# A change to a kernel

A Trainium2 kernel in raw Bass. Each change is traced through the code before it is run; then its result is given, and at the end why.

## The inputs

From the reference program:

~~~python
D_MODEL = 1024
BATCH = 1
SEQ = 256
DEPTH = 2
HEAD_DIM = 64
HEADS_A = 8
VDIM_A = 2 * HEAD_DIM
WIDTH_A = HEADS_A * VDIM_A
DILATED_GROUPS = ((128, 1), (512, 4), (2048, 16))
N_GROUPS_B = 3
HEADS_PER_GROUP_B = 4
HEADS_B = N_GROUPS_B * HEADS_PER_GROUP_B
WIDTH_B = HEADS_PER_GROUP_B * HEAD_DIM
D_FF = 4 * D_MODEL
ROPE_THETA = 500000.0
ROT_FRACTION = 4
Q_BLOCK = 128
EPS = 1e-6
NEG_INF = -1e30
Q_A_COLS = HEADS_A * 2 * HEAD_DIM
K_A_COLS = HEADS_A * 2 * HEAD_DIM
V_A_COLS = HEADS_A * VDIM_A
QKV_B_COLS = HEADS_B * HEAD_DIM
GATE_COLS = 2 * D_MODEL
IN_COLS = Q_A_COLS + K_A_COLS + V_A_COLS + 3 * QKV_B_COLS + GATE_COLS
IN_SPLITS = (
    Q_A_COLS,
    Q_A_COLS + K_A_COLS,
    Q_A_COLS + K_A_COLS + V_A_COLS,
    Q_A_COLS + K_A_COLS + V_A_COLS + QKV_B_COLS,
    Q_A_COLS + K_A_COLS + V_A_COLS + 2 * QKV_B_COLS,
    Q_A_COLS + K_A_COLS + V_A_COLS + 3 * QKV_B_COLS,
)
DEPTH_2 = 1
CTX_LEN = 256
GRID_W = 64
HY_WIDTH = 512
HY_BANDS = 16
def setup_inputs(seed=0):
    out = dict(first_inputs(seed))
    for name, value in second_inputs(seed + 1).items():
        if name != "x":
            out[name + "_2"] = value
    return out
def setup_inputs(seed=0):
    import zlib
    import numpy as np
    out = dict(_drawn_inputs(seed))
    spreads = {}
    factors = {'norm_mix_g': 6.361,
     'qk_gain_a': 8.0,
     'lambda_a': 5.119,
     'subln_g_a': 4.854,
     'qk_gain_b': 8.0,
     'gate_bias': 8.0,
     'norm2_post_2': 4.232,
     'hy_conv_b_2': 33.172,
     'hy_ffn_b1_2': 24.168,
     'hy_ffn_b2_2': 30.2,
     'hy_freq_2': 64.0,
     'rw_w_up_2': 2.823,
     'rw_ln_g_2': 50.43,
     'rw_ln_b_2': 200.0,
     'norm1_pre_2': 3.863,
     'norm1_post_2': 6.365,
     'hy_ffn_w1_2': 8.0,
     'hy_ffn_w2_2': 8.0,
     'hy_ffn_w3_2': 8.0,
     'rw_a0_2': 4.477,
     'rw_r_k_2': 2.817,
     'rw_k_k_2': 3.422}
    for name, (base, spread) in spreads.items():
        noise = np.random.default_rng([zlib.crc32(name.encode()), seed]).standard_normal(out[name].shape)
        drawn = base * np.exp(spread * noise) if base else spread * noise
        out[name] = jnp.asarray(drawn.astype(out[name].dtype))
    for name, factor in factors.items():
        out[name] = (out[name] * factor).astype(out[name].dtype)
    return out
~~~

## The kernel

This version passes the check below. Parts that the changes do not touch are left out, as marked.

~~~python
from contextlib import ExitStack
import numpy as np
import concourse.bass as bass
from concourse import mybir
F32 = mybir.dt.float32
I32 = mybir.dt.int32
ALU = mybir.AluOpType
ACT = mybir.ActivationFunctionType
AX = mybir.AxisListType
P = 128
D = 1024
KT = D // P
SEQ = 256
# ... lines 14 to 21 left out
HY_W = 512
# ... lines 23 to 25 left out
N_EXP = 16
D_EXP = 2048
CAP = 32
CT = 4
# ... lines 30 to 41 left out
def vector_columns():
    cols, at = {}, 0
    def add(name, n):
        nonlocal at
        cols[name] = (at, n)
        at += n
# ... lines 48 to 51 left out
    for name, n in (("c", 8), ("c_lat", 8), ("c_ctx", 8), ("mod_b", 48), ("norm1_pre", 8), ("norm1_post", 8),
                    ("norm2_pre", 8), ("norm2_post", 8), ("conv_w0", 12), ("conv_w1", 12), ("conv_w2", 12),
                    ("conv_b", 12), ("hy_bias", 4), ("mu0", 14), ("mu1", 14), ("w0", 8), ("a0", 8), ("k_k", 4),
# ... lines 55 to 59 left out
C_IDENT, C_MEAN64, C_MEAN1024, C_MEAN128, C_ROT = 0, 128, 256, 384, 512
C_UP, C_LOW, C_UPI, C_LOWI, C_ONES, C_OFF = 640, 768, 896, 1024, 1152, 1280
C_LATE = C_UP
C_EIGHTS, C_PICK, C_UNIT = C_OFF + 3 * 128, C_OFF + 4 * 128, C_OFF + 5 * 128
# ... lines 64 to 69 stand in the diff
    c[:, C_IDENT:C_IDENT + P] = np.eye(P)
    c[:, C_MEAN64:C_MEAN64 + P] = (i[:, None] // 64 == i[None] // 64) / 64.0
    c[:, C_MEAN1024:C_MEAN1024 + P] = 1.0 / 1024
    c[:, C_MEAN128:C_MEAN128 + P] = 1.0 / 128
    for base in (0, 64):
        for d in range(8):
            c[base + d + 8, C_ROT + base + d] = -1.0
            c[base + d, C_ROT + base + d + 8] = 1.0
# ... lines 78 to 90 left out
    for qt in range(TT):
        gap = np.abs(qt * P + i[:, None] - k[None])
        for g, dil in enumerate((1, 4, 16)):
            ok = (gap % dil == 0) & (gap <= 64 * dil)
            at = C_MASKB + qt * 768 + g * SEQ
            c[:, at:at + SEQ] = np.where(ok, 0.0, NEG)
    return c
def solve_constants():
# ... lines 99 to 105 stand in the diff
    return np.concatenate([(f(a) * (f(1) - s) + f(b) * s).astype(f), np.array([b], f)]).astype(f)
def hyena_constants():
    n = 2 * SEQ
    t = np.arange(SEQ)
    def rows(time, keep):
# ... lines 111 to 113 left out
        return np.concatenate([re, im], 1) * keep[:, None]
    fwd = np.concatenate([rows(t, np.ones(SEQ)), rows(n - t, (t > 0) * 1.0)], 0)
# ... lines 116 to 118 left out
    inv = np.concatenate([re, im], 0)
    t32 = linspace32(0, 1, SEQ)
    deltas = np.abs(linspace32(np.log(1e-2) / 1.5, np.log(1e-2) / 0.3, HY_W))
    window = np.exp(-(t32[:, None] * deltas[None]).astype(np.float64))
    bands = linspace32(1e-4, 15, 16)
    arg = ((bands[None] * (np.float32(2 * np.pi / SEQ) * np.arange(SEQ, dtype=np.float32))[:, None])
           .astype(np.float32).astype(np.float64))
    feat = np.concatenate([t32[:, None], np.cos(arg), -np.sin(arg)], 1).T
# ... lines 127 to 147 left out
    def cols(name, array, l, c0, c1, rows=D, step=512):
# ... lines 149 to 189 left out
def tiled_weights(arrays):
    tiled = {}
    for key, name, l, r0, rows, c0, w in weight_chunks():
        if name is None:
            continue
# ... lines 195 to 203 left out
def rwkv_steps():
    yield "rw", 4
    yield "rw", 5
    yield "lora", 0
    yield "rw", 6
    yield "rw", 7
    yield "scan", 0
    yield "centre", 0
    yield "mix", "ctx", 4
    yield "mix", "ctx", 6
# ... lines 214 to 229 stand in the diff
        if new:
# ... lines 231 to 238 stand in the diff
            yield "S0", q, 0
            yield "BK", q, 0
# ... lines 241 to 246 left out
        if new:
            yield "spread", g, 0
# ... lines 249 to 253 left out
        if new:
            yield "spread", g, 1
        if old:
            yield "U0", q, 1
        if old:
            yield "U", q, 1
# ... lines 260 to 265 stand in the diff
            if q >= 2:
                yield "Y", q, 1
# ... lines 268 to 272 left out
        if n == 2:
            yield "kraw", 1
        yield "AK", g, 0
        yield "AK", g, 1
        for lev in range(3, 6):
            for tile in range(4):
# ... lines 279 to 284 stand in the diff
                    yield "mix", "lat", 10
            if n == 2:
                if lev == 3:
# ... lines 288 to 295 stand in the diff
            elif ahead:
                yield ("exp", "km", "mul")[lev - 3], n
            if g >= 2 and lev in (3, 4):
                yield ("RB" if lev == 3 else "RK"), g, 0
# ... lines 300 to 309 stand in the diff
            yield "XT6", g, ci
    yield "S0", 3, 0
# ... lines 312 to 328 left out
class Jobs:
    def __init__(self):
        self.order, self.at, self.count, self.last_job_of_chunk = [], {}, {"v": 0, "s": 0}, {}
        self.row, self.before = {}, []
        add = self.add
# ... lines 334 to 403 left out
    def add(self, key, engine, chunks=()):
        n = len(self.order)
        self.at[key] = (n, engine, self.count[engine])
        self.count[engine] += 1
        self.order.append(key)
        for c in chunks:
            self.last_job_of_chunk[c] = n
# ... lines 411 to 416 left out
        self.before = now
# ... lines 418 to 432 left out
    def second_block(self):
        add = self.add
        add(("fH", 0), "s")
        add(("norm", "lat", 0), "s")
# ... lines 437 to 450 left out
        for ct in range(CT):
            add(("iy", ct), "v")
        for what, g, *at in rwkv_steps():
            if what == "vt":
# ... lines 455 to 465 stand in the diff
                    add((what, g, *at, par), "v")
            elif what == "U0":
# ... lines 468 to 472 left out
            elif what == "rw":
# ... lines 474 to 483 left out
            elif what in ("spread", "widen"):
# ... lines 485 to 503 left out
        for half in range(2):
# ... lines 505 to 540 left out
A_QK, A_VA, A_VB, A_GATES, A_OA, A_OB, A_WORK = 0, 7168, 9216, 10752, 14848, 16896, 17920
# ... lines 542 to 546 left out
R_ZL, R_ZC, R_LORA, R_GUP, R_RAWC, R_RAW = 0, 3584, 5888, 6912, 17664, 19986
R_RAWR, R_Y, R_KMS = 22566, 3584, 4608
R_KK, R_VT, R_A, R_LD, R_C, R_SET, R_BKT, R_U = 7424, 8448, 10496, 11520, 12544, 13568, 21760, 23808
R_SQ, R_ROOT, R_YOUT = 13568, 14592, 19200
E_GATES, E_MIX, E_G, E_MX, E_WORK, E_ROUTER, E_SLOTS, E_SL, E_AFF = 10496, 4096, 6144, 7424, 9472, 11776, 11904, 11936, 12448
# ... lines 552 to 554 left out
def build(nc, t, out):
# ... lines 556 to 570 left out
        earlier = [m for m in range(max(0, n - EXPERT_SLOTS - 2), n) if slot_of(m) == slot_of(n)]
        return earlier[-1] if earlier else None
    with ExitStack() as ctx:
        def sb(name, shape, dt=F32):
            return ctx.enter_context(nc.sbuf_tensor(name, shape, dt))
        def sem(name):
            return ctx.enter_context(nc.semaphore(name))
# ... lines 578 to 581 left out
        cst = sb("cst", [P, NCONST])
# ... lines 583 to 591 left out
        bank = [ctx.enter_context(nc.psum_tensor(f"bank{n}", [P, 512], F32)) for n in range(BANKS)]
        def ar(at, *shape, parts=slice(0, P)):
            n = int(np.prod(shape))
            v = arena[parts, at:at + n]
            if len(shape) == 1:
                return v
            names = " ".join(f"d{i}" for i in range(len(shape)))
            return v.rearrange(f"p ({names}) -> p {names}", **{f"d{i}": s for i, s in enumerate(shape) if i})
# ... lines 600 to 603 left out
        def const(at, n=P):
            return cst[:, at:at + n]
        eps = col("eps")
        stack = cols_of("stack")
        ident, mean64, mean1024 = const(C_IDENT), const(C_MEAN64), const(C_MEAN1024)
# ... lines 609 to 617 left out
        def wide(v, n):
# ... lines 619 to 622 left out
        bank_full = sem("bank_full")
# ... lines 624 to 647 left out
        lora_loaded, router_loaded = sem("lora_loaded"), sem("router_loaded")
        pads_zeroed, conv_done = sem("pads_zeroed"), sem("conv_done")
        filter_angle, filter_sin, abs_ready = sem("filter_angle"), sem("filter_sin"), sem("abs_ready")
# ... lines 651 to 656 stand in the diff
        bonus_in, y_done, y_squared, gate_in, yrw_ready = (sem("bonus_in"), sem("y_done"), sem("y_squared"),
                                                           sem("gate_in"), sem("yrw_ready"))
        x_mid = sem("x_mid")
# ... lines 660 to 664 left out
        def filled(eng, key, turns=0):
            n = jobs.at[key][0]
            eng.wait_ge(bank_full, n + 1 + turns * EXPERT_JOBS)
            return bank[n % BANKS]
        def emptied(eng, key, turns=0):
            _, e, k = jobs.at[key]
            eng.wait_ge(freed[e], k + 1 + turns * EXPERT_EMPTIED[e])
# ... lines 672 to 689 left out
        def slot_view(key):
            n = chunk_at[key]
            _, _, _, _, rows, _, w = chunks[n]
# ... lines 693 to 702 left out
        def chunk_source(n):
            key, name, l, _, rows, c0, w = chunks[n]
# ... lines 705 to 707 left out
        def slot_rows(key):
            n = chunk_at[key]
            _, _, _, _, rows, _, w = chunks[n]
# ... lines 711 to 714 left out
        def group(g):
            return SEQS[g // 2], g % 2
# ... lines 717 to 719 left out
        def mixed_tile(s, name):
            at = {"r": 0, "k": 4, "v": 8, "lora": 12, "lg": 13}[name]
            return (R_ZL + SEQ * at) if s == "lat" else (R_ZC + SEQ * (at - 4))
# ... lines 723 to 729 left out
        def held(k, at, n=512):
# ... lines 731 to 759 left out
        picked, solved, term = (rope[:, 0, 0:P], rope[:, 0, P:2 * P], rope[:, 1, 0:P])
# ... lines 761 to 766 left out
        block = ctx.enter_context(nc.Block())
        def second_pool(pool, chain):
            g = nc.gpsimd
            def g_add(to, other):
                return nc.gpsimd.tensor_tensor(to, to, other, ALU.add)
# ... lines 772 to 778 stand in the diff
            pool.dma_start(ar(B_W2, 64, parts=slice(0, 64)), t["ffn_w2"]).then_inc(filter_loaded, 16)
            pool.dma_start(ar(B_W3, 1024, parts=slice(0, 64)), t["ffn_w3"]).then_inc(filter_loaded, 16)
            pool.dma_start(ar(B_FEAT, SEQ, parts=slice(0, 33)), t["feat"]).then_inc(filter_loaded, 16)
# ... lines 782 to 785 left out
            lora = ar(R_LORA, 2, HY_W)
            pool.dma_start(lora[0:64], t["lora_w"].rearrange("d p n -> p d n")).then_inc(lora_loaded, 16)
            pool.dma_start(lora[64:128], t["lora_a"].rearrange("d p n -> p d n")).then_inc(lora_loaded, 16)
            pool.dma_start(ar(R_GUP, HY_W), t["lora_g"]).then_inc(lora_loaded, 16)
# ... lines 790 to 793 left out
            pool.wait_ge(h_ready, H_BEFORE[norm_number("lat", 0)] + 8)
# ... lines 795 to 799 left out
            for what, g, *at in rwkv_steps():
                if what != "NT":
                    continue
                for par in range(2):
                    tile = 2 * at[0] + par
                    emptied(pool, ("NT", g, at[0], par))
                    g_mask(xt_of(g, tile), mt_of(tile), rep(const(C_EIGHTS), 4)).then_inc(inverse_begun, 1)
                if at[0] == 1:
                    pool.wait_ge(inverse_begun, 4 * (g + 1))
                    for tile in range(4):
                        g_add(mt_of(tile), rep(ident, 4)).then_inc(unit_added, 1)
# ... lines 811 to 817 left out
            nc.gpsimd.tensor_tensor(ar(E_DIAG, KT, P), rep(ident, KT), wide(amp[:, 4, :], P), ALU.mult).then_inc(diag_ready, 1)
        def second_scalar(act, chain, free, norm, shifted):
            sc = nc.scalar
# ... lines 821 to 853 left out
            def gates(i):
                b = filled(act, ("gates2", i))
                free(sc.activation(ar(E_GATES + 512 * i, 512), b[:, :], ACT.Sigmoid), ("gates2", i))
            act.wait_ge(lora_mixed, 1)
            for s in SEQS:
                lw = ar(mixed_tile(s, "lora"), SEQ, parts=slice(0, 64))
                sc.activation(lw, lw, ACT.Tanh).then_inc(tanh_ready, 1)
            for what, g, *at in rwkv_steps():
                if what == "rw":
# ... lines 863 to 865 left out
                elif what == "ksq":
                    act.wait_ge(kk_raw, g + 1)
                    filled(act, ("S", 0, 1) if g else ("iy", 3))
                    sc.activation(ar(R_SQ, 1024), ar(R_KK, 1024), ACT.Square).then_inc(kk_squared, 1)
                elif what == "vt":
                    act.wait_ge(product_ready, 1)
# ... lines 872 to 886 stand in the diff
                                last = sc.activation(ar(to + SEQ * ct, SEQ), b[:, SEQ * i:SEQ * i + SEQ], ACT.Sigmoid,
                                                     bias=col(bias, 4 * d + ct))
                            free(last, (half, g, hf))
                elif what == "exp":
                    s, d = group(g)
                    act.wait_ge(decay_sums, g + 1)
                    act.wait_ge(kk_ready, g // 2 + 1)
# ... lines 894 to 896 left out
                    c, dm = ar(R_C, 1024), ar(R_LD, 1024)
                    at_in, bt_in, rt_in = ((dm, 1.0), (c, -1.0), (c, 1.0)) if d == 0 else ((c, -1.0), (dm, 1.0), (dm, -1.0))
                    sc.activation(ar(operand(g, "AT"), 1024), at_in[0], ACT.Exp, scale=at_in[1])
                    sc.activation(ar(operand(g, "BT"), 1024), bt_in[0], ACT.Exp, scale=bt_in[1])
                    if s == "lat":
                        sc.activation(ar(operand(g, "RT"), 1024), rt_in[0], ACT.Exp, scale=rt_in[1])
                    sc.activation(stat[:, 34 + 8 * d:42 + 8 * d], stat[:, 0:8], ACT.Exp).then_inc(decay_exp, 1)
                elif what == "BK":
                    for i, half in enumerate(("bT", "kT")):
# ... lines 906 to 926 left out
            lg = ar(mixed_tile("lat", "lg"), SEQ)
            sc.activation(lg, lg, ACT.Sigmoid).then_inc(gate_in, 1)
            act.wait_ge(y_done, 1)
            sc.activation(ar(R_SQ, 1024), ar(R_Y, 1024), ACT.Square).then_inc(y_squared, 1)
# ... lines 931 to 937 left out
            for i in range(4):
                b = filled(act, ("wo2", i))
                sc.activation(ar(E_WORK + 512 * i, 512), b[:, :], ACT.Square).then_inc(wo2_squared, 1)
# ... lines 941 to 943 left out
            for i in range(4):
                act.wait_ge(x_mid, i + 1)
                sc.activation(ar(E_WORK, KT, SEQ)[:, 2 * i:2 * i + 2], xT[:, 2 * i:2 * i + 2], ACT.Square).then_inc(mid_squared, 1)
# ... lines 947 to 990 left out
            def gate(k0, q, more):
                b = filled(act, ("eu", k0, q), more)
                sc.activation(ar(E_SL + 128 * q, 128), b[:, 0:128], ACT.Silu).then_inc(silu_ready, 1)
# ... lines 994 to 1007 left out
            for tt in range(TT):
                act.wait_ge(out_summed, tt + 1)
                sc.activation(stat[:, 26 + tt:27 + tt], stat[:, 24 + tt:25 + tt], ACT.Sqrt, bias=eps, scale=1.0 / D).then_inc(out_root, 1)
        def second_vector(dve, chain, free, norm):
# ... lines 1012 to 1016 left out
            for i in range(6):
# ... lines 1018 to 1029 left out
                dve.sem_inc(conv_done, 1)
# ... lines 1031 to 1036 left out
            def mix(s, tiles):
# ... lines 1038 to 1043 left out
                emptied(dve, ("rw", tiles[-1]))
# ... lines 1045 to 1069 left out
            dve.sem_inc(product_ready, 1)
            mix("ctx", [12])
            mix("lat", [12, 13])
            dve.sem_inc(lora_mixed, 1)
            y = ar(B_YHY, CT, SEQ)
            for ct in range(CT):
                b = filled(dve, ("iy", ct))
                free(v.tensor_scalar(y[:, ct], b[:, 0:SEQ], stat[:, 60 + ct:61 + ct], None, ALU.mult), ("iy", ct))
            emptied(dve, ("iy", 3))
            for ct in range(CT):
                last = v.scalar_tensor_tensor(out=y[:, ct], in0=z[:, ct], scalar=col("hy_bias", ct), in1=y[:, ct],
# ... lines 1081 to 1084 left out
            mix("lat", [0, 1, 2, 3])
            kk = ar(R_KK, CT, SEQ)
            ld, c_, a_ = ar(R_LD, 1024), ar(R_C, 1024), ar(R_A, 1024)
            for what, g, *at in rwkv_steps():
# ... lines 1089 to 1095 stand in the diff
                        last = v.tensor_scalar(kk[:, ct], k_[:, ct], col("k_k", ct), None, ALU.mult)
                    last.then_inc(kk_raw, 1)
                elif what == "mix":
                    mix(g, [at[0], at[0] + 1])
# ... lines 1100 to 1111 stand in the diff
                    for i in range(8):
                        last = v.tensor_tensor_scan(out=c_[:, i * P:(i + 1) * P], data0=const(C_ONES),
                                                    data1=ld[:, i * P:(i + 1) * P], initial=0.0, op0=ALU.mult, op1=ALU.add)
                    chain(last)
                elif what == "centre":
                    chain(v.tensor_scalar(stat[:, 0:8], rows(c_, P)[:, :, P - 1], 0.5, None, ALU.mult))
                    chain(v.tensor_tensor(rows(c_, P), rows(c_, P), wide(stat[:, 0:8], P), ALU.subtract))
                    v.tensor_tensor(ld, c_, ld, ALU.subtract).then_inc(decay_sums, 1)
                elif what == "km":
                    dve.wait_ge(decay_exp, g + 1)
                    km = ar(R_C, CT, SEQ)
                    for ct in range(CT):
                        last = v.tensor_scalar(km[:, ct], ar(R_A, CT, SEQ)[:, ct], col("k_a", ct), stat[:, 30 + ct:31 + ct],
                                               ALU.mult, ALU.add)
                    chain(last)
                    v.tensor_tensor(a_, a_, ar(R_KK, 1024), ALU.mult)
                    chain(v.tensor_tensor(km, km, ar(mixed_tile(s, "k"), CT, SEQ), ALU.mult))
                elif what == "mul":
                    at_, bt, kt_, rt = (ar(operand(g, x), 1024) for x in ("AT", "BT", "KT", "RT"))
                    v.tensor_tensor(kt_, bt, c_, ALU.mult)
                    if s == "lat":
# ... lines 1133 to 1141 left out
                elif what in ("NT", "AK", "RB", "RK"):
                    for par in range(2):
                        tile, key = 2 * at[0] + par, (what, g, *at, par)
                        to = mt_of(tile) if what == "NT" else score_of(what, tile)
# ... lines 1146 to 1150 left out
                elif what == "spread":
# ... lines 1152 to 1156 left out
                    for i, k in enumerate(order):
                        later = slice(k + 1, 8) if d == 0 else slice(0, k)
                        n = later.stop - later.start
                        part = term[:, 0:16 * n].rearrange("p (a b) -> p a b", b=n)
# ... lines 1161 to 1182 left out
                elif what == "S0":
                    cc, _ = chunk_tokens(g, at[0])
# ... lines 1185 to 1188 left out
                    v.tensor_tensor(state_in, state(d), wide(end_decay(g, cc), 64), ALU.mult).then_inc(state_scaled, 1)
                elif what == "Y":
                    _, tok = chunk_tokens(g, at[0])
                    for par in range(2):
                        part, key = slice(64 * par, 64 * par + 64), (what, g, *at, par)
# ... lines 1194 to 1200 left out
                elif what == "S":
                    cc, _ = chunk_tokens(g, at[0])
# ... lines 1203 to 1206 left out
                    v.tensor_tensor(state(d), state(d), wide(end_decay(g, cc), 64), ALU.mult).then_inc(state_done, 1)
            kms, r_, v_ = ar(R_KMS, CT, SEQ), ar(mixed_tile("lat", "r"), CT, SEQ), ar(mixed_tile("lat", "v"), CT, SEQ)
# ... lines 1209 to 1221 left out
            dve.sem_inc(y_done, 1)
# ... lines 1223 to 1229 left out
            for hf in range(2):
# ... lines 1231 to 1234 left out
                dve.sem_inc(yrw_ready, 1)
            emptied(dve, ("gates2", 7))
            for j in range(8):
# ... lines 1238 to 1244 left out
                dve.sem_inc(gated, 1)
# ... lines 1246 to 1264 left out
            v.tensor_tensor(aff, aff, wide(stat[:, 4:6], N_EXP), ALU.mult).then_inc(aff_ready, 1)
# ... lines 1266 to 1367 left out
        def second_tensor(pe, start, finish, chunk, product, four_sums, turn, columns, norm, normed, done):
# ... lines 1369 to 1384 left out
            h_of = normed("lat", 0)
# ... lines 1386 to 1390 left out
            for tt in range(TT):
                b = start(("zt", tt))
                pe.wait_ge(z_ready, 1)
                for ct in range(CT):
                    mm = turn(b[:, ct * P:(ct + 1) * P], ar(B_Z, CT, SEQ)[:, ct, tt * P:(tt + 1) * P])
# ... lines 1396 to 1404 left out
            for ct in range(CT):
                b = start(("iy", ct))
# ... lines 1407 to 1412 stand in the diff
                return [start((name, g, ci, par), par) for par in range(2)]
            def gates(i):
                w = chunk(("gates2", 0, i // 2))
                columns(("gates2", i), w, (2 * (i % 2), 2 * (i % 2) + 1), lambda k: hT[:, 0, k], KT)
            for what, g, *at in rwkv_steps():
                if what == "rw":
                    raw(g)
                    continue
                if what == "gates2":
                    gates(g)
                    continue
                if what == "mix":
                    continue
                s, d = group(g)
                ops = [ar(operand(g, x), CT, SEQ) for x in ("AT", "BT", "KT", "RT")]
                if what == "vt":
                    pe.wait_ge(value_mixed, g + 1)
                    vz = ar(mixed_tile(SEQS[g], "v"), CT, SEQ)
                    for tt in range(TT):
                        b = start(("vt", g, tt))
                        for ct in range(CT):
# ... lines 1434 to 1453 stand in the diff
                    a, c = {"NT": (ops[1], ops[0]), "AK": (ops[2], ops[0]), "RB": (ops[1], ops[3]), "RK": (ops[2], ops[3])}[what]
                    banks = paired(what, g, at[0])
                    pe.wait_ge(prep_done, g + 1)
                    for p in range(CT):
                        mms = [product(banks[par][:, p * P:(p + 1) * P], [(a[pars[par], p, tok], c[pars[par], p, tok])])
                               for par in range(2)]
                    for mm in mms:
                        finish(mm)
                elif what == "T":
                    lev, tile = at
                    b = start((what, g, *at))
                    emptied(pe, ("widen", g, tile) if lev == 2 else ("XT", g, lev, tile))
# ... lines 1466 to 1468 left out
                elif what == "W":
                    lev, tile = at
                    b = start((what, g, *at))
                    if lev == 3:
                        pe.wait_ge(unit_added, 4 * g + tile + 1)
                    emptied(pe, ("T", g, lev - 1, tile))
# ... lines 1475 to 1477 left out
                elif what == "XT":
                    lev, tile = at
                    b = start((what, g, *at))
                    emptied(pe, ("W", g, lev, tile))
# ... lines 1482 to 1484 left out
                elif what == "pick":
                    b = start((what, g))
                    for tile in range(4):
                        pe.wait_ge(inverse_begun, 4 * g + tile + 1)
                        mm = product(b[32 * tile:32 * tile + 32, 0:P], [(const(C_PICK + 32 * p, 32), xt_of(g, tile)[:, p]) for p in range(CT)])
# ... lines 1490 to 1508 stand in the diff
                    emptied(pe, ("T", g, 5, 2 * at[0] + 1))
                    for par in range(2):
# ... lines 1511 to 1515 left out
                elif what == "XT6":
                    near, far = pars if d == 0 else pars[::-1]
# ... lines 1518 to 1525 left out
                elif what == "BK":
                    _, tok = chunk_tokens(g, at[0])
# ... lines 1528 to 1531 left out
                        finish(mm)
                elif what == "U0":
# ... lines 1534 to 1539 stand in the diff
                        for i in range(2):
                            mms = []
                            for par in range(2):
                                part = pars[par]
                                a, c = ((score_of("AK", 2 * at[0] + par)[:, p], vt[:, p, part]),
                                        (ops[0][part, p, tok], state_in[part, p]))[i]
                                mms.append(nc.tensor.matmul(banks[par][:, p * 64:(p + 1) * 64], a, c, start=(i == 0), stop=(i == 1)))
                    for mm in mms:
# ... lines 1548 to 1553 stand in the diff
                        for p in range(CT):
                            o = 256 * par + 64 * p
                            mm = product(b[:, o:o + 64], [(xt_of(g, 2 * at[0] + par)[:, p], first_u[:, par, p])])
                    finish(mm)
                elif what == "Y":
                    cc, tok = chunk_tokens(g, at[0])
                    vt = ar(R_VT + 1024 * (g // 2), TT, CT, P)[:, cc]
                    banks = paired(what, g, at[0])
                    emptied(pe, ("RK", g, at[0], 1))
                    emptied(pe, ("U", g, at[0]))
                    for p in range(CT):
                        for i in range(3):
                            mms = []
                            for par in range(2):
                                part, tile = pars[par], 2 * at[0] + par
                                a, c = ((state_in[part, p], ops[3][part, p, tok]),
                                        (solved_u[:, par, p], score_of("RB", tile)[:, p]),
                                        (vt[:, p, part], score_of("RK", tile)[:, p]))[i]
                                mms.append(nc.tensor.matmul(banks[par][part, p * P:(p + 1) * P], a, c, start=(i == 0), stop=(i == 2)))
                    for mm in mms:
                        finish(mm)
                elif what == "S":
                    cc, _ = chunk_tokens(g, at[0])
                    vt = ar(R_VT + 1024 * (g // 2), TT, CT, P)[:, cc]
# ... lines 1578 to 1580 left out
                    for p in range(CT):
                        for i in range(2):
                            for par in range(2):
                                part = pars[par]
# ... lines 1585 to 1591 left out
            for hf in range(2):
                b = start(("gmean", hf))
                finish(product(b[:, :], [(mean64, ar(R_Y + 512 * hf, 512))]))
            gates(4)
            for hf in range(2):
                b = start(("gvar", hf))
                pe.wait_ge(y_squared, 1)
                finish(product(b[:, :], [(mean64, ar(R_SQ + 512 * hf, 512))]))
            gates(5)
            pe.wait_ge(gate_in, 1)
            for hf in range(2):
                b = start(("gup", hf))
                for i in range(2):
                    ct = 2 * hf + i
                    mm = product(b[:, i * SEQ:(i + 1) * SEQ], [(ar(R_GUP, HY_W)[:, ct * P:(ct + 1) * P], ar(mixed_tile("lat", "lg"), SEQ))])
# ... lines 1607 to 1611 left out
            for j in range(8):
                b = start(("branch2", j))
                product(b[:, 0:SEQ], [(wh[:, k, j * P:(j + 1) * P], ar(B_YHY, CT, SEQ)[:, k]) for k in range(CT)])
# ... lines 1615 to 1623 stand in the diff
                    mm = nc.tensor.matmul(b[:, 0:SEQ], mean1024, work[:, k], start=(k == 0), stop=(k == KT - 1))
                return mm
            for i in range(4):
# ... lines 1627 to 1642 left out
            keep_busy(b, 4)
# ... lines 1644 to 1647 left out
            banks = [start(("router", tt), tt) for tt in range(TT)]
            keep_busy(banks[0], 3)
            for k in range(KT):
                h = normed("moe", 0)(k)
                mms = [nc.tensor.matmul(banks[tt][:, 0:N_EXP], h[:, tt * P:(tt + 1) * P], ar(E_ROUTER, KT, N_EXP)[:, k],
# ... lines 1653 to 1684 left out
            def expert(k0, e, more):
# ... lines 1686 to 1743 left out
                for what, q, tt in combine_steps(k0):
# ... lines 1745 to 1750 left out
                    toks, _ = columns_of_combined(q, tt)
# ... lines 1752 to 1760 left out
        def _(sp):
            def middle_experts():
                first = chunk_at[("w1", 1, 0)]
                with sp.Fori(1, N_EXP - 1) as e:
                    for i in range(12):
# ... lines 1766 to 1768 left out
                        _, _, _, _, rows, c0, w = chunks[n]
# ... lines 1770 to 1796 left out
        def _(pool):
# ... lines 1798 to 1800 left out
            pool.dma_start(cst[:, 0:C_LATE], t["consts"][:, 0:C_LATE]).then_inc(const_loaded, 16)
            pool.dma_start(ar(A_WORK, TT, D), t["x"].rearrange("(a p) d -> p a d", p=P)).then_inc(x_loaded, 16)
            pool.wait_ge(slot_loaded[FIRST_ADA - 1], 16)
            pool.dma_start(cst[:, C_LATE:], t["consts"][:, C_LATE:]).then_inc(late_loaded, 16)
            for l in range(DEPTH):
# ... lines 1806 to 1812 left out
                for j in range(8):
                    pool.wait_ge(gated, 8 * l + j + 1)
                    mix = ar(A_QK + SEQ * j, SEQ)
                    nc.gpsimd.tensor_tensor(mix, mix, ar(A_WORK + SEQ * (j % 4), SEQ), ALU.add).then_inc(mix_ready, 1)
            second_pool(pool, chain)
        @block.scalar
        def _(act):
# ... lines 1820 to 1832 left out
            def shifted(tag, l, shift, target):
                for k in range(KT):
                    act.wait_ge(scaled_ready, SCALED_BEFORE[norm_number(tag, l)] + k + 1)
                    nc.scalar.activation(target[:, k], target[:, k], ACT.Identity, bias=shift(k)).then_inc(h_ready, 1)
# ... lines 1837 to 1855 left out
            for to, name in ((cond(0), "c"), (cond(1)[:, :, 0:16], "c_lat"), (cond(1)[:, :, 16:32], "c_ctx")):
                nc.scalar.activation(to, wide(cols_of(name), to.shape[2]), ACT.Silu).then_inc(cond_ready, 1)
# ... lines 1858 to 1962 left out
        def _(dve):
# ... lines 1964 to 1986 left out
            def modulations(now):
                for name, l, c in before:
                    key = (name, l, c)
                    to, bias = (mods[l % 2], ("ada_b", l)) if name == "ada" else (mod, "mod_b")
# ... lines 1991 to 2061 left out
            for l in range(DEPTH):
# ... lines 2063 to 2077 left out
                for i in range(14 + 3):
                    if 1 <= i <= 14:
# ... lines 2080 to 2089 left out
                        dve.sem_inc(qk_normed, 1)
# ... lines 2091 to 2175 left out
                for j in range(8):
# ... lines 2177 to 2182 left out
                    dve.sem_inc(gated, 1)
# ... lines 2184 to 2206 left out
        def _(pe):
            done = [0]
            def start(key, ahead=0):
                n = done[0] + ahead
                assert jobs.order[n] == key, (n, jobs.order[n], key)
                if n >= BANKS:
                    emptied(pe, jobs.order[n - BANKS])
                return bank[n % BANKS]
            def finish(mm):
                mm.then_inc(bank_full, 1)
                done[0] += 1
# ... lines 2218 to 2221 left out
            def product(out_, pairs):
                for i, (a, b) in enumerate(pairs):
                    mm = nc.tensor.matmul(out_, a, b, start=(i == 0), stop=(i == len(pairs) - 1))
                return mm
# ... lines 2226 to 2316 left out
            for l in range(DEPTH):
# ... lines 2318 to 2352 left out
                for h in range(HEADS_A + 2):
                    if h < HEADS_A:
                        banks = [start(("sA", l, h, c), c) for c in range(2)]
                        for qt in range(TT):
                            mms = []
# ... lines 2358 to 2387 left out
                def scores_of_pair(turn):
                    pair, qt = divmod(turn, 2)
                    heads = heads_of_turn(turn)
                    for half, groups in enumerate(((0, 1), (2,))):
                        banks = [start(("sB", l, u, half), n) for n, u in enumerate(heads)]
                        for i, g in enumerate(groups):
                            mms = []
                            for n in range(2):
                                part = slice(64 * n, 64 * n + 64)
# ... lines 2397 to 2401 left out
                def branch_of_pair(turn):
                    w = chunk(("wa", l, turn))
                    banks = [start(("branchA", l, 2 * turn + i), i) for i in range(2)]
                    for ks in (range(6), range(6, KT)):
                        if turn == 0:
                            pe.wait_ge(oa_ready, 4 * l + (4 if ks.stop == KT else 3))
                        mms = []
# ... lines 2409 to 2470 left out
def host_arrays(i):
# ... lines 2472 to 2475 left out
        at, n = VEC[name]
# ... lines 2477 to 2500 left out
    inv = np.zeros(P, np.float32)
# ... lines 2502 to 2512 left out
    at, n = VEC["stack"]
# ... lines 2514 to 2539 left out
~~~

## The check

Each version is built for the chip and then run in the instruction-level simulator with its race detector on. The run must end, and the outputs must be finite and agree with the reference within bounds. A version can fail by a data race, a semaphore race, a deadlock, NaN or inf, wrong values, a read of memory that it has not written, or a refusal by the build. The simulator fills memory that was never written with NaN and refuses most reads of bytes that still belong to an earlier tile.

## Change 1, to the kernel above

~~~diff
--- before.py
+++ after.py
@@ -64,6 +64,7 @@
 C_MASKB = C_OFF + 6 * 128
 C_SPREAD, C_WIDEN = C_MASKB, C_MASKB + 8 * 128
 NCONST = C_MASKB + 2 * 768
+C_HEADS, C_WIDE = C_MEAN128, C_ROT
 def shape_constants():
     c = np.zeros((P, NCONST), np.float32)
     i = np.arange(P)
@@ -99,7 +100,9 @@
     i = np.arange(P)
     spread = [(i[:, None] // 8 == i[None] // 8) & (i[:, None] % 8 == k) for k in range(8)]
     widen = [(i[:, None] % 32 // 8 == p) & (i[:, None] % 8 == i[None] % 8) for p in range(CT)]
-    return np.concatenate(spread + widen, 1).astype(np.float32)
+    heads = (i[:, None] // 64 == i[None] // 16) & (i[None] < 32)
+    wide = (i[:, None] % 32 == 0) & (i[None] < 64) | (i[:, None] % 32 == 16) & (i[None] >= 64)
+    return np.concatenate(spread + widen + [heads, wide], 1).astype(np.float32)
 def linspace32(a, b, n):
     f = np.float32
     s = np.arange(n - 1, dtype=f) / f(n - 1)
@@ -214,16 +217,15 @@
     yield "kraw", 0
     yield "ksq", 0
     yield "rw", 8
+    yield "kk", 0
     yield "rw", 9
-    yield "kk", 0
+    yield "kinv", 0
+    yield "kwide", 0
     yield "rw", 10
-    yield "kinv", 0
     yield "exp", 0
-    yield "rw", 11
-    yield "mix", "ctx", 8
-    yield "mix", "ctx", 10
     yield "km", 0
     yield "mul", 0
+    yield "rw", 11
     for g in range(4):
         q, n, new, old = g - 1, g + 1, g < 4, g > 0
         ahead = n < 4
@@ -231,8 +233,7 @@
             yield "NT", g, 0
             yield "NT", g, 1
             if g == 0:
-                yield "vt", 0
-                yield "mix", "lat", 4
+                yield "mix", "ctx", 8
             if ahead:
                 yield "lora", n
         if old:
@@ -260,6 +261,8 @@
         if new:
             for tile in range(4):
                 yield "widen", g, tile
+            if g == 0:
+                yield "mix", "ctx", 10
             if ahead:
                 yield "scan", n
         if old:
@@ -279,6 +282,8 @@
                 yield "W", g, lev, tile
             if n == 1:
                 if lev == 3:
+                    yield "vt", 0
+                    yield "mix", "lat", 4
                     yield "mix", "lat", 6
                     yield "mix", "lat", 8
                 if lev == 5:
@@ -288,8 +293,6 @@
                     yield "ksq", 1
                 if lev == 4:
                     yield "vt", 1
-                    yield "kinv", 1
-                    yield "exp", n
                 if lev == 5:
                     yield "km", n
                     yield "mul", n
@@ -300,10 +303,15 @@
                 yield ("RB" if lev == 3 else "RK"), g, 1
             for tile in range(4):
                 yield "XT", g, lev, tile
+            if lev == 4 and n == 2:
+                yield "kwide", 1
             for tile in range(4):
                 yield "T", g, lev, tile
             if lev == 3 and n == 2:
                 yield "kk", 1
+                yield "kinv", 1
+            if lev == 4 and n == 2:
+                yield "exp", n
         for ci in range(2):
             yield "W6", g, ci
         for ci in range(2):
@@ -455,11 +463,13 @@
                 for tt in range(TT):
                     add(("vt", g, tt), "s")
             elif what == "kk":
+                add(("kk", g), "s")
+            elif what == "kwide":
                 for hf in range(2):
-                    add(("kk", g, hf), "s")
+                    add(("kwide", g, hf), "v")
             elif what == "lora":
-                for half in ("lw", "la"):
-                    for hf in range(2):
+                for hf in range(2):
+                    for half in ("lw", "la"):
                         add((half, g, hf), "s")
             elif what in ("NT", "AK", "RB", "RK", "Y"):
                 for par in range(2):
@@ -651,6 +661,7 @@
         z_ready, product_ready, hyena_done = sem("z_ready"), sem("product_ready"), sem("hyena_done")
         lora_mixed, value_mixed, tanh_ready = sem("lora_mixed"), sem("value_mixed"), sem("tanh_ready")
         kk_raw, kk_squared, kk_ready = sem("kk_raw"), sem("kk_squared"), sem("kk_ready")
+        kk_inverted = sem("kk_inverted")
         decay_sums, decay_exp, prep_done = sem("decay_sums"), sem("decay_exp"), sem("prep_done")
         inverse_begun, state_scaled, state_done = sem("inverse_begun"), sem("state_scaled"), sem("state_done")
         solve_loaded, unit_added, blocks_solved = sem("solve_loaded"), sem("unit_added"), sem("blocks_solved")
@@ -772,7 +783,9 @@
             def g_mask(to, of, mask):
                 return nc.gpsimd.tensor_tensor(to, of, mask, ALU.mult)
             pool.wait_ge(h_ready, H_BEFORE[norm_number("mlp", DEPTH - 1)] + 8)
-            pool.dma_start(cst[:, C_SPREAD:], t["solve"]).then_inc(solve_loaded, 16)
+            pool.dma_start(cst[:, C_SPREAD:], t["solve"][:, 0:NCONST - C_SPREAD]).then_inc(solve_loaded, 16)
+            for at, n in ((C_HEADS, 0), (C_WIDE, 1)):
+                pool.dma_start(const(at), t["solve"][:, NCONST - C_SPREAD + P * n:NCONST - C_SPREAD + P * n + P]).then_inc(solve_loaded, 16)
             emptied(pool, ("mod", 0, 11))
             pool.dma_start(ar(B_STAGE, TT, D), t["ctx"].rearrange("(a p) d -> p a d", p=P)).then_inc(ctx_loaded, 16)
             pool.dma_start(ar(B_W1, 64, parts=slice(0, 33)), t["ffn_w1"]).then_inc(filter_loaded, 16)
@@ -872,15 +885,14 @@
                     for tt in range(TT):
                         copy(("vt", g, tt), ar(R_VT + 1024 * g + 512 * tt, 512))
                 elif what == "kk":
-                    for hf in range(2):
-                        b = filled(act, ("kk", g, hf))
-                        free(sc.activation(ar(R_ROOT + 512 * hf, 512), b[:, :], ACT.Sqrt, scale=64.0), ("kk", g, hf))
+                    b = filled(act, ("kk", g))
+                    free(sc.activation(ar(R_ROOT, SEQ), b[:, 0:SEQ], ACT.Sqrt), ("kk", g))
                 elif what == "lora":
                     d = g % 2
                     if g:
                         act.wait_ge(prep_done, g)
-                    for half, to, bias in (("lw", R_LD, "w0"), ("la", R_A, "a0")):
-                        for hf in range(2):
+                    for hf in range(2):
+                        for half, to, bias in (("lw", R_LD, "w0"), ("la", R_A, "a0")):
                             b = filled(act, (half, g, hf))
                             for i in range(2):
                                 ct = 2 * hf + i
@@ -1089,7 +1101,7 @@
                 if what in ("rw", "mix", "gates2"):
                     s, d = None, None
                 else:
-                    s, d = group(2 * g) if what in ("kraw", "kinv") else group(g)
+                    s, d = group(2 * g) if what in ("kraw", "kinv", "kwide") else group(g)
                 if what == "kraw":
                     k_ = ar(mixed_tile(s, "k"), CT, SEQ)
                     for ct in range(CT):
@@ -1100,12 +1112,17 @@
                     if at[0] == 10:
                         dve.sem_inc(value_mixed, 1)
                 elif what == "kinv":
-                    emptied(dve, ("kk", g, 1))
-                    inv = ar(R_ROOT, 1024)
+                    emptied(dve, ("kk", g))
+                    inv = ar(R_ROOT, SEQ)
                     chain(v.tensor_scalar(inv, inv, 1e-12, None, ALU.max))
-                    chain(v.reciprocal(inv, inv))
-                    v.tensor_tensor(ar(R_KK, 1024), ar(R_KK, 1024), inv, ALU.mult).then_inc(kk_ready, 1)
-                    dve.wait_ge(kk_ready, g + 1)
+                    v.reciprocal(inv, inv).then_inc(kk_inverted, 1)
+                elif what == "kwide":
+                    for hf in range(2):
+                        b = filled(dve, (what, g, hf))
+                        half = ar(R_KK + 512 * hf, 512)
+                        free(v.tensor_tensor(half, half, b[:, :], ALU.mult), (what, g, hf))
+                    emptied(dve, (what, g, 1))
+                    dve.sem_inc(kk_ready, 1)
                 elif what == "scan":
                     emptied(dve, ("la", g, 1))
                     chain(v.tensor_scalar(ld, ld, DECAY_SCALE, None, ALU.mult))
@@ -1407,6 +1424,9 @@
                 pe.wait_ge(product_ready, 1)
                 finish(product(b[:, 0:SEQ], [(ar(B_HF, 4, HY_W)[:, m, ct * P:(ct + 1) * P], ar(B_INV, 4, SEQ)[:, m])
                                              for m in range(4)]))
+            def keep_busy(b, n):
+                for _ in range(n):
+                    nc.tensor.matmul(b[:, :], ident, cst[:, 0:512], start=True, stop=True)
             pe.wait_ge(lora_loaded, 48)
             pars = [slice(0, 64), slice(64, 128)]
             def paired(name, g, ci):
@@ -1434,20 +1454,30 @@
                             mm = turn(b[:, ct * P:(ct + 1) * P], vz[:, ct, tt * P:(tt + 1) * P])
                         finish(mm)
                 elif what == "kk":
+                    b = start(("kk", g))
+                    pe.wait_ge(solve_loaded, 48)
+                    pe.wait_ge(kk_squared, g + 1)
+                    for ct in range(CT):
+                        mm = product(b[32 * ct:32 * ct + 32, 0:SEQ], [(const(C_HEADS, 32), ar(R_SQ + SEQ * ct, SEQ))])
+                    finish(mm)
+                elif what == "kwide":
+                    pe.wait_ge(kk_inverted, g + 1)
                     for hf in range(2):
-                        b = start(("kk", g, hf))
-                        pe.wait_ge(kk_squared, g + 1)
-                        finish(product(b[:, :], [(mean64, ar(R_SQ + 512 * hf, 512))]))
+                        b = start((what, g, hf))
+                        for i in range(2):
+                            part = slice(32 * (2 * hf + i), 32 * (2 * hf + i) + 32)
+                            mm = product(b[:, i * SEQ:(i + 1) * SEQ], [(cst[part, C_WIDE:C_WIDE + P], ar(R_ROOT, SEQ, parts=part))])
+                        finish(mm)
                 elif what == "lora":
                     pe.wait_ge(tanh_ready, g // 2 + 1)
-                    for half, part in (("lw", pars[0]), ("la", pars[1])):
-                        rhs = ar(mixed_tile(s, "lora"), SEQ, parts=part)
-                        for hf in range(2):
-                            b = start((half, g, hf))
-                            for i in range(2):
-                                ct = 2 * hf + i
-                                mm = product(b[:, i * SEQ:(i + 1) * SEQ],
-                                             [(ar(R_LORA, 2, HY_W, parts=part)[:, d, ct * P:(ct + 1) * P], rhs)])
+                    for hf in range(2):
+                        banks = [start((half, g, hf), n) for n, half in enumerate(("lw", "la"))]
+                        for i in range(2):
+                            ct = 2 * hf + i
+                            mms = [product(banks[n][:, i * SEQ:(i + 1) * SEQ],
+                                           [(ar(R_LORA, 2, HY_W, parts=part)[:, d, ct * P:(ct + 1) * P],
+                                             ar(mixed_tile(s, "lora"), SEQ, parts=part))]) for n, part in enumerate(pars)]
+                        for mm in mms:
                             finish(mm)
                 elif what in ("NT", "AK", "RB", "RK"):
                     _, tok = chunk_tokens(g, at[0])
@@ -1490,19 +1520,25 @@
                     finish(mm)
                 elif what == "spread":
                     b = start((what, g, *at))
-                    pe.wait_ge(solve_loaded, 16)
                     emptied(pe, ("pick", g))
                     for i, k in enumerate(solve_order(g)[at[0]]):
                         mm = product(b[:, i * P:(i + 1) * P], [(const(C_SPREAD + P * k), picked)])
                     finish(mm)
                 elif what == "widen":
-                    tile = at[0]
-                    part = slice(32 * tile, 32 * tile + 32)
-                    b = start((what, g, tile))
+                    if at[0]:
+                        continue
+                    banks = [start((what, g, tile), tile) for tile in range(4)]
+                    if g == 0:
+                        keep_busy(banks[0], 2)
                     pe.wait_ge(blocks_solved, g + 1)
                     for p in range(CT):
-                        mm = product(b[:, p * P:(p + 1) * P], [(cst[part, C_WIDEN + P * p:C_WIDEN + P * (p + 1)], solved[part])])
-                    finish(mm)
+                        mms = []
+                        for tile in range(4):
+                            part = slice(32 * tile, 32 * tile + 32)
+                            mms.append(product(banks[tile][:, p * P:(p + 1) * P],
+                                               [(cst[part, C_WIDEN + P * p:C_WIDEN + P * (p + 1)], solved[part])]))
+                    for mm in mms:
+                        finish(mm)
                 elif what == "W6":
                     near, far = pars if d == 0 else pars[::-1]
                     b = start((what, g, *at))
@@ -1534,6 +1570,8 @@
                     cc, tok = chunk_tokens(g, at[0])
                     vt = ar(R_VT + 1024 * (g // 2), TT, CT, P)[:, cc]
                     banks = paired(what, g, at[0])
+                    if g < 3 and at[0] == 1:
+                        keep_busy(banks[0], 2)
                     emptied(pe, ("AK", g, at[0], 1))
                     pe.wait_ge(state_scaled, 2 * g + at[0] + 1)
                     for p in range(CT):
@@ -1548,6 +1586,8 @@
                         finish(mm)
                 elif what == "U":
                     b = start((what, g, *at))
+                    if g < 3 and at[0] == 1:
+                        keep_busy(b, 1)
                     emptied(pe, ("XT6", g, at[0]))
                     emptied(pe, ("U0", g, at[0], 1))
                     for par in range(2):
@@ -1615,9 +1655,6 @@
                 finish(product(b[:, SEQ:512], [(wr[:, k, j * P:(j + 1) * P], ar(R_YOUT, CT, SEQ)[:, k]) for k in range(CT)]))
             pe.wait_ge(mix_ready, 8 * (DEPTH + 1))
             work = ar(E_WORK, KT, SEQ)
-            def keep_busy(b, n):
-                for _ in range(n):
-                    nc.tensor.matmul(b[:, :], ident, cst[:, 0:512], start=True, stop=True)
             def mean_of(b, ready, i):
                 pe.wait_ge(ready, i + 1)
                 for k in (2 * i, 2 * i + 1):
~~~

### Trace

1. The hunks in order.
- `C_HEADS, C_WIDE` alias cst columns 384:512 and 512:640, the old mean128 and rot.
- `solve_constants` grows by `heads` and `wide`, from 1536 to 1792 columns.
- `rwkv_steps` moves `kk 0`, `kinv 0`, `rw 11`, `mix ctx 8/10`, `vt 0`, `mix lat 4`, `kinv 1` and `exp 2`, and adds `kwide 0/1`.
- Jobs: `kk` becomes one "s" job, `kwide` adds two "v" jobs, and `lora` is reordered to hf then half.
- New semaphore `kk_inverted`.
- Pool: three DMAs on `solve_loaded`.
- ScalarE: `kk` writes 256 columns of R_ROOT; the lora loops are swapped.
- VectorE: `kinv` is narrow, and `kwide` multiplies R_KK by a bank.
- TensorE: `keep_busy` moves up; new `kk`, `kwide`, paired lora and four-bank `widen`; fillers in `widen`, `U0` and `U`.

2. Constant load. NCONST - C_SPREAD = 2*768 = 1536, which equals the 8*128 + 4*128 columns of spread and widen. The extras sit at 1536:1664 and 1664:1792, inside 1792. Three DMAs give 48 on `solve_loaded`. TensorE waits `pe.wait_ge(solve_loaded, 48)` at the first `kk`, before any spread, so the dropped wait for 16 is covered. No partial wait is printed.

3. Do live readers lose mean128 or rot? The pool first waits `h_ready, H_BEFORE[norm_number("mlp", DEPTH - 1)] + 8`, after the last attention of the first model. Any second-block reader of rot would be in left-out lines; none is printed. `keep_busy` reads `cst[:, 0:512]`, which covers C_HEADS, but its first call follows the wait for 48. The values it reads are finite.

4. Arithmetic of `kk`. `heads` has one at (row, col) when row//64 == col//16 and col < 32. For ct, output partitions 32ct..32ct+15 hold the sum over head 2ct, and the next 16 hold head 2ct+1. The old code took the mean over 64 times 64, so dropping `scale=64.0` is right. The four matmuls have K=128 and write quadrants 0, 32, 64 and 96 of one bank. These are different column tiles with one row extent, which the Trainium skill's PSUM page permits. All 128 partitions of columns 0:256 are written before ScalarE reads them.

5. Arithmetic of `kwide`. In `wide`, `&` binds before `|`: row%32 == 0 feeds columns below 64, and row%32 == 16 feeds the rest. With part 32*ct, the output is head 2ct in the lower half and 2ct+1 in the upper. hf=0 gives ct 0 and 1, hf=1 gives ct 2 and 3, matching `R_KK + 512 * hf`. Values are right.

6. Placement of `kwide`'s matmuls. For hf=0, i=0: operands at partitions 0:32, output `b[:, 0:256]`. For i=1: operands at partitions 32:64, output `b[:, 256:512]` of the same `b`. For hf=1 the row tiles are 64:96 and 96:128, again into one bank. So two adjacent matmuls with K=32 sit in different row tiles and write the same bank on all four quadrants. Does anything separate them? Between them are only the second weight load and nothing else: no semaphore, no full-K matmul.

7. Does queue order suffice? "The Trainium skill", page "PSUM — Partial Sum Buffer", says different row tiles may not access one bank at the same time and that software has to synchronise them; it reports the collision error, or silently wrong sums, for two such writes at one bank and quadrant. "TensorE: Matmul & The Clock Gate" says matmuls on distinct row groups run concurrently, starting about 4 ns apart, though in order. Disjoint columns do not help, because the rule is by bank and quadrant. Nothing closes this.

8. Comparison with the printed row-tiled code. `lora` puts lw (0:64) and la (64:128) in `banks[0]` and `banks[1]`. `widen` gives each 32-row tile `banks[tile]`. `U0` and `Y` put each par in `banks[par]`; their full-K matmuls share rows with the half-K ones, so they cannot overlap. Only `kwide` mixes row tiles in one bank.

9. Semaphores and same-engine hazards for kk. kraw writes R_KK and increments `kk_raw`; ScalarE squares it, TensorE sums, ScalarE frees `kk`, VectorE waits `emptied(dve, ("kk", g))`. That orders kraw before the in-place multiply. The max is chained, and the reciprocal increments `kk_inverted`, which TensorE awaits at g+1. After both halves, `emptied(dve, (what, g, 1))` precedes `dve.sem_inc(kk_ready, 1)`, so `exp` overwrites R_ROOT (14592, inside the set at 13568) only after TensorE has read it. Counts 1 and 2 match g//2+1 for g=0 and g=2.

10. Job order. Jobs, TensorE and ScalarE all give lw0, la0, lw1, la1; `scan` waits for `("la", g, 1)`, the last. The four widen yields are contiguous, so start with ahead 0..3 meets the asserted order, and bank n+3-8 is an earlier, already issued job. At n=2 the order is T3, kk, kinv, W4, XT4, kwide, T4, exp on all engines. No wait points forward.

11. Moved mixes. R_RAWC is 17664..19986, and operand set 1 begins at 17664. `mix ctx 8` and `mix ctx 10` now run after NT 0 and widen 0, but before `scan 1` on VectorE; `exp 1` needs `decay_sums` 2, which comes later. `exp 0` touches the set from 13568 up to 17664 only. `vt 0` waits `value_mixed` 1, raised by ctx 10 earlier. `mix lat 4` lands at lev 3, before `mul 1` at lev 5. The layout of `xt_of` and `mt_of` is left out.

12. Fillers. `keep_busy(banks[0], 2)` writes a bank already granted by `start`, with start=True, and the real group starts afresh. Row extents overlap, so these writes are ordered. They close.

13. Weighing. Values, waits, job order and lifetimes hold on the printed lines. The one open place is `kwide`: `b[:, i * SEQ:(i + 1) * SEQ]` written from row tiles 32*(2*hf+i) in one bank with nothing between, met before the first `exp 0`. If the checker models row-tile concurrency, it is reported there on the first pair. If it treats TensorE as plainly in order, the outputs would be correct. The forecast is a PSUM bank conflict, with real doubt about whether the checker tracks it.

Verdict before the run: it fails with a data race (chance of passing: 45 in 100).

### Result

The version failed with a data race.

~~~text
PsumBankConflict: PSUM bank conflict (core 0): PE WRITE(bank6) and the earlier PE WRITE(bank6) both use PSUM bank 6, partitions 0-31, and nothing orders them: the earlier instruction is PE instruction #3395 and engine PE is only synchronized with PE instructions through #3386. PSUM collision: two Tensor Engine matmuls from different row tiles (stationary operands at SBUF partitions 0 and 32, tiling mode 32x128) write the same PSUM bank quadrant (partitions 0-127 and 0-127) without ordering. The PE array runs different row tiles of one tiling mode concurrently; on trn2 this is NRT error 1004 (PSUM_COLLISION) at 4 or more fp32 columns per matmul and silently wrong sums at 1-2 columns.
Prior Instruction I-9086 :  PE Matmult wait:S[freed_scalar]>=208 out=[dt.float32@bank6_set:[[512, 128], [1, 256]]] in=[dt.float32@arena_set+14592:[[25344, 32], [1, 256]], dt.float32@cst_set+512:[[3584, 32], [1, 128]]] start_tensor_calc=True stop_tensor_calc=True tile_size=(32, 128) tile_position=(0, 0) 
Current Instruction I-9087 :  PE Matmult out=[dt.float32@bank6_set+256:[[512, 128], [1, 256]]] in=[dt.float32@arena_set+825600:[[25344, 32], [1, 256]], dt.float32@cst_set+115200:[[3584, 32], [1, 128]]] start_tensor_calc=True stop_tensor_calc=True tile_size=(32, 128) tile_position=(32, 0)  update:S[bank_full]++1
~~~

## Trying a fix

Steps 6 and 7 found it: the message's I-9086 and I-9087 are the `i` = 0 and 1 products of `kwide`, `hf` 0, at row tiles 0 and 32 in bank 6. `hf` 1 repeats the slip at 64 and 96. Each row tile needs its own bank.

~~~diff
--- before.py
+++ after.py
@@ -466,6 +466,6 @@
                 add(("kk", g), "s")
             elif what == "kwide":
-                for hf in range(2):
-                    add(("kwide", g, hf), "v")
+                for ct in range(CT):
+                    add(("kwide", g, ct), "v")
             elif what == "lora":
                 for hf in range(2):
@@ -1118,9 +1118,8 @@
                     v.reciprocal(inv, inv).then_inc(kk_inverted, 1)
                 elif what == "kwide":
-                    for hf in range(2):
-                        b = filled(dve, (what, g, hf))
-                        half = ar(R_KK + 512 * hf, 512)
-                        free(v.tensor_tensor(half, half, b[:, :], ALU.mult), (what, g, hf))
-                    emptied(dve, (what, g, 1))
+                    for ct in range(CT):
+                        b = filled(dve, (what, g, ct))
+                        free(v.tensor_tensor(kk[:, ct], kk[:, ct], b[:, 0:SEQ], ALU.mult), (what, g, ct))
+                    emptied(dve, (what, g, CT - 1))
                     dve.sem_inc(kk_ready, 1)
                 elif what == "scan":
@@ -1463,10 +1462,8 @@
                 elif what == "kwide":
                     pe.wait_ge(kk_inverted, g + 1)
-                    for hf in range(2):
-                        b = start((what, g, hf))
-                        for i in range(2):
-                            part = slice(32 * (2 * hf + i), 32 * (2 * hf + i) + 32)
-                            mm = product(b[:, i * SEQ:(i + 1) * SEQ], [(cst[part, C_WIDE:C_WIDE + P], ar(R_ROOT, SEQ, parts=part))])
-                        finish(mm)
+                    for ct in range(CT):
+                        b = start((what, g, ct))
+                        part = slice(32 * ct, 32 * ct + 32)
+                        finish(product(b[:, 0:SEQ], [(cst[part, C_WIDE:C_WIDE + P], ar(R_ROOT, SEQ, parts=part))]))
                 elif what == "lora":
                     pe.wait_ge(tanh_ready, g // 2 + 1)
~~~

Four consecutive jobs take four banks, so no `kwide` bank sees two row tiles, and `start` orders each bank's next use after its emptying. All engines count four jobs, and VectorE raises `kk_ready` after the last. Each call adds two jobs, which shifts later bank numbers; the waits follow `jobs.at` and still point backwards. A second fault past this point, in the moved mixes or left-out lines, remains possible, but passing is likelier. Chance of passing: 77 in 100.

The patched version passed the check.

The pass confirms that one bank per row tile removes the conflict; it was not run on a chip. This cures the fault and keeps the change, giving up two-slice banks: four half-filled ones and four VectorE multiplies per `kwide`. "Each row tile needs its own bank" is too strong, since a wait on the first product's completion before the second would order them too.

## Why change 1 failed

The deciding rule is on the Trainium skill's PSUM page: different row tiles may not access one bank at the same time, and software must synchronise them. The former kernel was safe because each `kk` product was one K=128 matmul with `mean64`, alone in its bank.

The hazard is real on a chip too: at this width the page gives the collision error. This kernel was not run on one.

The trace in hindsight. The forecast was right, and for the real cause. Steps 6 and 7 decided it, refusing both queue order and disjoint columns as a closure. The doubt left in step 13, whether the check models row tiles as concurrent, is settled by the message: it does. The comparison in step 8, that `lora` and `widen` give each row tile its own bank, and step 12 on the fillers agree with the patched version, which keeps those lines and passes. Steps 3 and 11 rested in part on left-out lines: not every reader of the old constants is printed, nor is the layout of `operand`, `xt_of` and `mt_of`, so only the pass of the patched version supports those parts. The trace named no second fault, and the run of the patched version showed none.

To carry over. When TensorE matmuls have their stationary operands in different row tiles, check that they do not write the same quadrant of one PSUM bank, or that a wait on the earlier one's completion orders them; queue order and separate columns of one bank are not enough.
